# A change to a kernel

A Trainium2 kernel in Tile. Each change is traced through the code before it is run; then its result is given, and at the end why.

## The inputs

From the reference program:

~~~python
D_MODEL = 2048
BATCH = 1
SEQ = 256
DEPTH = 1
HEAD_DIM = 128
N_FOX = 6
N_SB = 6
N_MEM = 4
N_MEM_TOK = 256
D_FF = 5632
CONV_W = 3
BLOCK_Q = 128
N_BRANCH = 3
EPS = 1e-6
FOX_W = N_FOX * HEAD_DIM
SB_W = N_SB * HEAD_DIM
MEM_W = N_MEM * HEAD_DIM
IN_COLS = 3 * FOX_W + N_FOX + 3 * SB_W + MEM_W + N_BRANCH * D_MODEL
kernel_name = 'fox_stickbreak_memory_gated_hybrid'
_drawn_inputs = setup_inputs
def setup_inputs(seed: int = 0) -> dict:
    key = jax.random.key(seed)
    ks = jax.random.split(key, 24)
    f32 = jnp.float32
    nrm = lambda k, shape, fan_in: jax.random.normal(k, shape, f32) * (fan_in ** -0.5)
    gain = lambda k, shape: 1.0 + 0.05 * jax.random.normal(k, shape, f32)
    x = jax.random.normal(ks[0], (BATCH, SEQ, D_MODEL), f32)
    mem = jax.random.normal(ks[1], (BATCH, N_MEM_TOK, D_MODEL), f32)
    b_forget = (jnp.linspace(1.0, 6.0, N_FOX, dtype=f32)[None, :]
                + 0.1 * jax.random.normal(ks[4], (DEPTH, N_FOX), f32))
    return {
        'x': x,
        'mem': mem,
        'g_mix': gain(ks[2], (DEPTH, D_MODEL)),
        'w_in': nrm(ks[3], (DEPTH, D_MODEL, IN_COLS), D_MODEL),
        'b_forget': b_forget,
        'g_q_fox': gain(ks[5], (DEPTH, HEAD_DIM)),
        'g_k_fox': gain(ks[6], (DEPTH, HEAD_DIM)),
        'g_mem': gain(ks[7], (DEPTH, D_MODEL)),
        'w_mem_kv': nrm(ks[8], (DEPTH, D_MODEL, 2 * MEM_W), D_MODEL),
        'g_q_mem': gain(ks[9], (DEPTH, HEAD_DIM)),
        'g_k_mem': gain(ks[10], (DEPTH, HEAD_DIM)),
        'w_br_fox': nrm(ks[11], (DEPTH, FOX_W, D_MODEL), FOX_W),
        'w_br_sb': nrm(ks[12], (DEPTH, SB_W, D_MODEL), SB_W),
        'w_br_mem': nrm(ks[13], (DEPTH, MEM_W, D_MODEL), MEM_W),
        'b_gate': 0.01 * jax.random.normal(ks[14], (DEPTH, N_BRANCH, D_MODEL), f32),
        'w_out': nrm(ks[15], (DEPTH, D_MODEL, D_MODEL), D_MODEL),
        'g_ffn': gain(ks[16], (DEPTH, D_MODEL)),
        'w_up': nrm(ks[17], (DEPTH, D_MODEL, 2 * D_FF), D_MODEL),
        'conv_w': nrm(ks[18], (DEPTH, CONV_W, 2 * D_FF), CONV_W),
        'conv_b': 0.01 * jax.random.normal(ks[19], (DEPTH, 2 * D_FF), f32),
        'w_down': nrm(ks[20], (DEPTH, D_FF, D_MODEL), D_FF),
    }
def setup_inputs(seed=0):
    import zlib
    import numpy as np
    out = dict(_drawn_inputs(seed))
    spreads = {}
    factors = {'g_q_fox': 6.513,
     'g_k_fox': 7.273,
     'g_mem': 8.0,
     'g_q_mem': 8.0,
     'g_k_mem': 8.0,
     'b_gate': 8.0,
     'conv_b': 29.339,
     'g_ffn': 5.923}
    for name, (base, spread) in spreads.items():
        noise = np.random.default_rng([zlib.crc32(name.encode()), seed]).standard_normal(out[name].shape)
        drawn = base * np.exp(spread * noise) if base else spread * noise
        out[name] = __import__('jax').numpy.asarray(drawn.astype(out[name].dtype))
    for name, factor in factors.items():
        out[name] = (out[name] * factor).astype(out[name].dtype)
    return out
~~~

## The kernel

This version passes the check below. Parts that the changes do not touch are left out, as marked.

~~~python
from collections import deque
from contextlib import ExitStack
import concourse.bass as bass
import concourse.tile as tile
from concourse import mybir
from concourse.masks import make_identity
from concourse._compat import with_exitstack
F32 = mybir.dt.float32
F32R = mybir.dt.float32r
AF = mybir.ActivationFunctionType
ALU = mybir.AluOpType
AX = mybir.AxisListType
P = 128
S = 256
NT = S // P
D = 2048
KT = D // P
HD = 128
N_FOX, N_SB, N_MEM = 6, 6, 4
FOX_W, SB_W, MEM_W = N_FOX * HD, N_SB * HD, N_MEM * HD
D_FF = 5632
FT = D_FF // P
EPS = 1e-6
SCALE = HD ** -0.5
NEG = -3.0e38
C_LOGIT = 3 * FOX_W
C_SB = C_LOGIT + N_FOX
C_MQ = C_SB + 3 * SB_W
C_GATE = C_MQ + MEM_W
PIECE = 1024
WBUFS = 4
SBUFS = 4
BLOCKS = 14
WINDOW = 2
PLANS = ("eeeee" + "se" * 5 + "sse" + "s" + "eee", "e" + "sse" * 4 + "ssse" + "sssee")
ALL_FOUR = {(0, 6), (0, 7)} | {(1, p) for p in range(14) if p not in (4, 6, 8, 11)}
AHEAD = 2
GATE_PLANS = (("e" * 8, "essessee", "essessee"), ("eeesssee", "essessee", "essessee"))
GATE_SEVENS = 4
EARLY = (
# ... lines 41 to 43 left out
EARLY_AT = (4, 9, 14, 20, 26, 32, 38, 50, 56, 62, 68, 74, 80, 92, 94)
OUT_PLANS = ("eeesssee", "eessseee")
OUT_SEVENS = 3
NSEVEN = tuple(plan.count("s") for plan in PLANS)
@with_exitstack
# ... lines 49 to 73 left out
):
    nc = tc.nc
    nc.scalar.preload_act_table_set("natural_log_exp_and_others")
    cst = ctx.enter_context(tc.tile_pool(name="cst", bufs=1))
    wp = ctx.enter_context(tc.tile_pool(name="wp", bufs=WBUFS))
    xt_pool = ctx.enter_context(tc.tile_pool(name="xt_pool", bufs=1))
    sm = ctx.enter_context(tc.tile_pool(name="sm", bufs=4))
    idle = cst.tile([P, 384], mybir.dt.bfloat16, name="idle")
    nc.vector.memset(idle, 0.0)
    sm_pad = sm.tile([P, 160], F32, tag="pad", bufs=1, name="sm_pad")
    nc.gpsimd.memset(sm_pad, 0.0)
    ppx = ctx.enter_context(ExitStack())
    pp = ppx.enter_context(tc.tile_pool(name="pp", bufs=8, space=bass.MemoryType.PSUM))
    xrs = ctx.enter_context(ExitStack())
    xrp = xrs.enter_context(tc.tile_pool(name="xrp", bufs=1, side="right", reuse_waits="tile"))
    dram = ctx.enter_context(tc.tile_pool(name="dram", bufs=1, space=bass.MemoryType.DRAM))
    pp2 = []
    def bank(name):
        if pp2:
            return two_banks(name)[:, 0]
        return pp.tile([P, 512], F32, tag="bank", name=name)
    spare = bank("spare")
    def keep_busy(n):
        for _ in range(n):
            tc.keep_in_program_order(
                nc.tensor.matmul(spare[:, :384], lhsT=idle[:, :P], rhs=idle, start=True, stop=True)
            )
    waiting, active, window = deque(), [], [WINDOW]
    def later(gen):
        waiting.append(gen)
    def tick():
        if not pinned[0]:
            more_sums()
        while waiting and len(active) < window[0]:
            active.append([waiting.popleft(), 0])
        for a in list(active):
            if a[1] > 0:
                a[1] -= 1
                continue
            try:
                a[1] = next(a[0]) or 0
            except StopIteration:
                active.remove(a)
    issued = set()
    extras, early, since = [], list(EARLY), [0]
    def more_sums():
        since[0] += 1
        if since[0] in EARLY_AT:
            extras.append([early_sum(*early.pop(0)), 0])
        for a in list(extras):
            if a[1] > 0:
                a[1] -= 1
                continue
            try:
                a[1] = next(a[0]) or 0
            except StopIteration:
                extras.remove(a)
    def until(*names):
        while not issued.issuperset(names):
            yield
    def finish():
        while waiting or active:
            tick()
    pinned, in_order = [True], [False]
    def pin(ins):
        if pinned[0]:
            tc.keep_in_program_order(ins)
    def piece(src, a, n, name):
        raw = wp.tile([P, PIECE], F32, tag="raw", name=f"raw_{name}")
        hi = wp.tile([P, PIECE], F32R, tag="hi", bufs=SBUFS, name=f"hi_{name}")
        lo = wp.tile([P, PIECE], F32R, tag="lo", bufs=SBUFS, name=f"lo_{name}")
        m = a * n
        load = nc.sync.dma_start(raw[:, :m].rearrange("p (a n) -> p a n", a=a), src)
# ... lines 147 to 153 left out
        )
    def passes(o, xk, t, wh, wl, first, last):
        xh = xk[:, t * P : (t + 1) * P]
        xl = xk[:, S + t * P : S + (t + 1) * P]
        nc.tensor.matmul(o, lhsT=xh, rhs=wh, start=first, stop=False)
        nc.tensor.matmul(o, lhsT=xl, rhs=wh, start=False, stop=False)
        nc.tensor.matmul(o, lhsT=xh, rhs=wl, start=False, stop=last)
    def product(x_of, w, nk, n0, n, name):
        ps = [bank(f"{name}_{t}") for t in range(NT)]
        wv = w.rearrange("(k p) n -> p k n", p=P)
# ... lines 164 to 173 left out
    def split_to(dst, src):
        nc.scalar.copy(dst[:, :S], src)
        nc.vector.tensor_tensor(dst[:, S:], src, dst[:, :S].bitcast(F32), ALU.subtract)
# ... lines 177 to 201 left out
    ident = cst.tile([P, P], F32, name="ident")
    make_identity(nc, ident)
    xres = xrp.tile([P, NT, D], F32, name="xres")
    xv = x[0].rearrange("(t p) d -> p t d", p=P)
    mv = mem[0].rearrange("(t p) d -> p t d", p=P)
    memres = xt_pool.tile([P, NT, D], F32, tag="xt", name="memres")
    def load_rows(q, srcs, name):
        n = sum(r for _, r in srcs)
        rows = cst.tile([n, P], F32, name=f"rows_{name}")
        at_row = 0
        for src, r in srcs:
            q.dma_start(rows[at_row : at_row + r, :], src)
            at_row += r
        return rows
    def to_columns(rows, dst, name):
        n = rows.shape[0]
        ps = bank(f"cols_{name}")
        nc.tensor.transpose(ps[:, :n], rows, ident[:n, :n])
        pin(nc.vector.tensor_copy(dst, ps[:, :n]))
    tiles_of = lambda g: g.rearrange("(k p) -> k p", p=P)
    def mem_piece(k):
        pin(nc.sync.dma_start(memres[:, :, k * P : (k + 2) * P], mv[:, :, k * P : (k + 2) * P]))
    rows_mem = load_rows(nc.scalar, [(tiles_of(g_mem[0]), KT)], "mem")
    mem_piece(0)
    bfor = cst.tile([P, N_FOX], F32, name="bfor")
    ones = cst.tile([P, P], F32, name="ones")
    nc.gpsimd.memset(ones, 1.0)
    upto = cst.tile([P, P], F32, name="upto")
# ... lines 230 to 232 left out
    after = cst.tile([P, P], F32, name="after")
    nc.gpsimd.affine_select(
        after, ones, pattern=[[-1, P]], compare_op=ALU.is_gt, fill=0.0, base=0, channel_multiplier=1
    )
    qscale = cst.tile([P, 1], F32, name="qscale")
    nc.vector.memset(qscale, SCALE)
    keep_busy(7)
    gmem_c = cst.tile([P, KT], F32, name="gmem_c")
    to_columns(rows_mem, gmem_c, "mem")
    gmix_c = cst.tile([P, 2 * KT + 4], F32, name="gmix_c")
# ... lines 243 to 245 left out
    gh = cst.tile([P, 4], F32, name="gh")
    taps = cst.tile([P, 4, 2 * FT], F32, name="taps")
# ... lines 248 to 266 left out
    def rsqrt_mean(dst, ss, n, count, name):
        a = sm.tile([P, 16], F32, tag="nwa", name=f"nwa_{name}")
        t = sm.tile([P, 16], F32, tag="nwt", name=f"nwt_{name}")
        y = sm.tile([P, 16], F32, tag="nwy", name=f"nwy_{name}")
        a, t, y = a[:, :n], t[:, :n], y[:, :n]
        nc.vector.tensor_scalar(a, ss, 1.0 / count, EPS, ALU.mult, ALU.add)
        nc.scalar.activation(t, a, AF.Ln)
        nc.scalar.activation(y, t, AF.Exp, scale=-0.5)
        nc.vector.tensor_tensor(t, y, y, ALU.mult)
        nc.vector.scalar_tensor_tensor(t, t, -0.5, a, ALU.mult, ALU.mult)
        nc.vector.scalar_tensor_tensor(dst, t, 1.5, y, ALU.add, ALU.mult)
    def square_part(ss, src, n, name):
        for t in range(NT):
            junk = sm.tile([P, 512], F32, tag="junk", bufs=2, name=f"junk_{name}_{t}_{n}")
            tc.keep_in_program_order(
                nc.scalar.activation(
                    junk, src[:, t, n * 512 : (n + 1) * 512], AF.Square, accum_out=ss[:, t, n : n + 1]
                )
            )
    def row_rstd(dst, ss, name):
        tot = sm.tile([P, NT], F32, tag="tot", name=f"tot_{name}")
        nc.vector.tensor_reduce(tot, ss, AX.X, ALU.add)
        rsqrt_mean(dst, tot, NT, D, name)
    rstd = cst.tile([P, NT], F32, name="rstd")
    rstd_m = cst.tile([P, NT], F32, name="rstd_m")
    rstd_f = cst.tile([P, NT], F32, name="rstd_f")
    ssm = cst.tile([P, NT, 4], F32, name="ssm")
    ssx = cst.tile([P, NT, 4], F32, name="ssx")
    ssf = cst.tile([P, NT, 4], F32, name="ssf")
    mix = ctx.enter_context(ExitStack())
    op = mix.enter_context(tc.tile_pool(name="op", bufs=1))
    bp = mix.enter_context(tc.tile_pool(name="bp", bufs=BLOCKS))
    gp = mix.enter_context(tc.tile_pool(name="gp", bufs=4))
    def block(name, dt=F32):
        return bp.tile([P, 1024], dt, tag="blk", name=name)
# ... lines 302 to 304 left out
    def early_sum(nn, b, p):
# ... lines 306 to 314 left out
        add = lambda o, i: nc.vector.tensor_tensor(o, o, i, ALU.add)
# ... lines 316 to 320 left out
        sums_of[nn, b, p] = [dram.tile([P, PIECE], F32, name=f"T{j}_{name}") for j in range(2)]
# ... lines 322 to 326 left out
    def heads_of(b):
        return b.rearrange("p (h s) -> p h s", h=4)
    def rows_of(b):
        return b.rearrange("p (t n) -> p t n", t=NT)
    def plain_heads(ps, rs, name):
        y = rows_of(block(f"y_{name}"))
        for t in range(NT):
            nc.scalar.activation(y[:, t], ps[t], AF.Copy, scale=rs[:, t : t + 1])
        return y
    def norm_heads(ps, rs, name):
        y = plain_heads(ps, rs, name)
        ss = sm.tile([P, NT * 4], F32, tag="hss", name=f"hss_{name}")
        for t in range(NT):
            sq = sm.tile([P, 512], F32, tag="junk", bufs=2, name=f"sq_{name}_{t}")
# ... lines 341 to 344 left out
        r = sm.tile([P, NT * 4], F32, tag="hr", name=f"hr_{name}")
# ... lines 346 to 370 left out
    memT = op.tile([P, KT, 2 * S], F32R, tag="ot", name="memT")
    def x_piece(k):
        pin(nc.sync.dma_start(xres[:, :, k * P : (k + 2) * P], xv[:, :, k * P : (k + 2) * P]))
    def x_squares():
        for j in range(4):
            square_part(ssx, xres, j, "x")
            yield
        row_rstd(rstd, ssx, "x")
    kv = [[bank(f"kv_{c}_{t}") for t in range(NT)] for c in range(2)]
    kvw = w_mem_kv[0].rearrange("(k p) n -> p k n", p=P)
    def kv_part(k, c, wh, wl):
        for t in range(NT):
            passes(kv[c][t], memT[:, k], t, wh, wl, k == 0, k == KT - 1)
    kvp = {}
    def kv_half(k, c):
        wh, wl = piece(kvw[:, k : k + 1, c * 512 : (c + 1) * 512], 1, 512, f"kv{k}_{c}")
        kvp[k, c] = wh[:, 0], wl[:, 0]
    def kv_whole(k):
        wh, wl = piece(kvw[:, k : k + 1, :], 1, 1024, f"kv{k}")
        for c in range(2):
            cols = slice(c * 512, (c + 1) * 512)
            kvp[k, c] = wh[:, 0, cols], wl[:, 0, cols]
# ... lines 393 to 397 left out
    for k in range(KT):
# ... lines 399 to 418 left out
        if k == 9:
            row_rstd(rstd_m, ssm, "m")
            xT = xt_pool.tile([P, KT, 2 * S], F32R, tag="xt", name="xT")
# ... lines 422 to 436 left out
    oT = op.tile([P, N_FOX + N_SB + N_MEM, 2 * S], F32R, tag="ot", name="oT")
    def softmax_rows(dst, src, name):
        nm = sm.tile([P, 1], F32, tag="nm", name=f"nm_{name}")
        nc.vector.tensor_reduce(nm, src, AX.X, ALU.max, negate=True)
        rs = sm.tile([P, 1], F32, tag="rs", name=f"rs_{name}")
        nc.scalar.activation(dst, src, AF.Exp, bias=nm, accum_out=rs)
        nc.vector.reciprocal(rs, rs)
        nc.vector.tensor_scalar(dst, dst, rs, None, ALU.mult)
    def weighted(pT, v, h, oh, o):
        c = slice((h % 4) * HD, (h % 4 + 1) * HD)
        vh = v[h // 4]
        nc.tensor.matmul(o[:, :S], lhsT=vh[:, 0, c], rhs=pT[:, :S], start=True, stop=False)
        nc.tensor.matmul(o[:, P:S], lhsT=vh[:, 1, c], rhs=pT[:, S : S + P], start=False, stop=True)
        split_to(oT[:, oh, :], o[:, :S])
    ps = proj(C_MQ, MEM_W, "mq")
    finish()
    keep = tc.keep_in_program_order
    xrs.close()
    gx = ctx.enter_context(ExitStack())
    gxp = gx.enter_context(tc.tile_pool(name="gx", bufs=1, side="right", reuse_waits="tile"))
    rbc = cst.tile([P, S], F32, name="rbc")
    nrstd = cst.tile([P, NT], F32, name="nrstd")
    FS3, FS1, FS2, FS4 = range(4)
    xf = [gxp.tile([P, 4, 2, P], F32R, name=f"xf{p}") for p in range(GATE_SEVENS)]
    def x_forms(p):
        flat = xT[:, 2 * p : 2 * p + 3].rearrange("p k s -> p (k s)").bitcast(F32)
        v = flat[:, :1024].rearrange("p (k l t q) -> p k l t q", k=2, l=2, t=NT)
        d = sm.tile([P, 512], F32, tag="junk", bufs=2, name=f"xd_{p}").rearrange("p (f l q) -> p f l q", f=2, l=2)
        r = block(f"xfr_{p}")[:, :512].rearrange("p (f q) -> p f q", f=4)
        g = rbc.rearrange("p (k q) -> p k q", k=2)
        two = flat[:, : 2 * 640].rearrange("p (a b) -> p a b", b=640)[:, :, :512]
        two = two.rearrange("p a (l t q) -> p a l t q", l=2, t=NT)[:, :, :, 0]
        tt = nc.vector.tensor_tensor
# ... lines 470 to 523 left out
    fl = cst.tile([P, NT, N_FOX], F32, name="fl")
# ... lines 525 to 529 left out
    lf = cst.tile([P, NT, N_FOX], F32, name="lf")
    ab = cst.tile([P, NT, N_FOX], F32, name="ab")
    cq = cst.tile([P, NT, N_FOX], F32, name="cq")
# ... lines 533 to 536 left out
    def running_sums():
        yield 2
        cps = bank("cps")
        nc.tensor.matmul(cps[:, :N_FOX], lhsT=upto, rhs=lf[:, 0], start=True, stop=True)
        nc.tensor.matmul(cps[:, 8 : 8 + N_FOX], lhsT=ones, rhs=lf[:, 0], start=True, stop=False)
        nc.tensor.matmul(cps[:, 8 : 8 + N_FOX], lhsT=upto, rhs=lf[:, 1], start=False, stop=True)
        nc.vector.tensor_copy(cq[:, 0], cps[:, :N_FOX])
        nc.vector.tensor_copy(cq[:, 1], cps[:, 8 : 8 + N_FOX])
        issued.add("sums")
    def fox_head(h):
# ... lines 547 to 555 left out
        A = bank(f"fa_{h}")
        B = bank(f"fb_{h}")
# ... lines 558 to 590 left out
    def diagonal(a):
        for c in (0, S):
            nc.gpsimd.affine_select(
                a[:, c : c + P], a[:, c : c + P], pattern=[[1, P]], compare_op=ALU.is_gt,
                fill=0.0, base=0, channel_multiplier=-1,
            )
    def sb_head(h):
# ... lines 598 to 601 left out
        Z = bank(f"z_{h}")
# ... lines 603 to 650 left out
    def load_1k(src, name):
        at = ring[0][turns[0] % len(ring[0])]
        turns[0] += 1
        if at == "w":
            raw = wp.tile([P, PIECE], F32, tag="raw", name=name)
        else:
            raw = block(name)
        keep(nc.sync.dma_start(raw[:, : src.shape[1]], src))
        return raw
    def halves(src, name):
        n = src.shape[1]
        hi = wp.tile([P, PIECE], F32R, tag="hi", bufs=SBUFS, name=f"hi_{name}")
        lo = wp.tile([P, PIECE], F32R, tag="lo", bufs=SBUFS, name=f"lo_{name}")
        pin(nc.scalar.copy(hi[:, :n], src))
        pin(nc.vector.tensor_tensor(lo[:, :n], src, hi[:, :n].bitcast(F32), ALU.subtract))
        return [(hi[:, i : i + 512], lo[:, i : i + 512]) for i in range(0, n, 512)]
    def triple(o, a, w, first=False, last=False):
        nc.tensor.matmul(o, lhsT=a[0], rhs=w[0], start=first, stop=False)
        nc.tensor.matmul(o, lhsT=a[1], rhs=w[0], start=False, stop=False)
        nc.tensor.matmul(o, lhsT=a[0], rhs=w[1], start=False, stop=last)
    def x_of(k, t):
        return xT[:, k, t * P : (t + 1) * P], xT[:, k, S + t * P : S + (t + 1) * P]
    def xf_of(p, f):
        return xf[p][:, f, 0], xf[p][:, f, 1]
    def by_eight(p, src, X, name, first, last, A):
        w = {}
        def make(k):
            def prep():
                w[k] = halves(load_1k(src(k), f"raw_{name}_{k}"), f"{name}_{k}")
            return prep
        def use(k):
            def run():
                if first and k == 2 * p:
                    X.extend(bank(f"{name}_x{i}") for i in range(4))
                for t in range(NT):
                    for n in range(2):
                        triple(X[2 * t + n], A(k, t), w[k][n], first and k == 2 * p)
            return run
        def close():
            for t in range(NT):
                for n in range(2):
                    for k in (2 * p, 2 * p + 1):
                        triple(X[2 * t + n], A(k, t), w[k][n], last=k == 2 * p + 1)
        k0, k1 = 2 * p, 2 * p + 1
        return [(make(k0), (lambda: None) if last else use(k0)), (make(k1), close if last else use(k1))]
    def by_seven(p, src, X, Y, name, first, last, A, F, sums=None):
        k0, k1 = 2 * p, 2 * p + 1
        w, raw = {}, {}
        add = lambda o, i: keep(nc.vector.tensor_tensor(o, o, i, ALU.add))
        def p0():
            raw[0] = load_1k(src(k0)[:, :512] if sums else src(k0), f"raw_{name}_{k0}")
            (w["00"],) = halves(raw[0][:, :512], f"{name}_{k0}")
        def p1():
            raw[1] = load_1k(src(k1), f"raw_{name}_{k1}")
            w["10"], w["11"] = halves(raw[1], f"{name}_{k1}")
            if sums:
                for j in range(2):
                    raw[j] = load_1k(sums[j], f"raw_{name}_{p}t{j}")
                return
            add(raw[0][:, :512], raw[0][:, 512:])
            add(raw[0][:, 512:], raw[1][:, 512:])
            add(raw[1][:, 512:], raw[0][:, :512])
            add(raw[1][:, :512], raw[1][:, 512:])
        def p2():
            w["T1"], w["T3"] = halves(raw[0], f"{name}_{p}t13")
        def p3():
            w["T4"], w["T2"] = halves(raw[1], f"{name}_{p}t42")
        def u0():
            if first:
                Y.extend(bank(f"{name}_y{i}") for i in range(4))
            triple(Y[0], A(k0, 0), w["00"], first, last)
        def u1():
            triple(X[0], A(k1, 0), w["10"])
            triple(X[1], F(p, FS4), w["11"])
        def u2():
            triple(Y[2], F(p, FS1), w["T1"], first, last)
            triple(Y[3], F(p, FS3), w["T3"], first, last)
        def u3():
            triple(Y[1], F(p, FS2), w["T2"], first, last)
            triple(X[2], A(k1, 1), w["T4"])
# ... lines 731 to 733 left out
    def behind(n, do):
        todo_at.setdefault(n, []).append(do)
    def gate_block(nn, b, plan, alone):
        name = f"g{nn}_{b}"
        src = lambda k: wv_in[:, k, C_GATE + b * D + nn * PIECE : C_GATE + b * D + (nn + 1) * PIECE]
        X, Y, bgs, gs = [], [], [], []
        s, ns = 0, plan.count("s")
        straight = list(range(KT // 2 - 1, ns - 1, -1))
# ... lines 742 to 744 left out
        tt = lambda o, i, c: pin(nc.vector.tensor_tensor(o, i, c, ALU.add))
        def bias():
            for n in range(2):
                n0 = nn * PIECE + n * 512
                bg = gp.tile([P, 512], F32, tag="bg", name=f"bg_{name}_{n}")
                keep(nc.sync.dma_start(bg, b_gate[0, b, n0 : n0 + 512].partition_broadcast(P)))
                bgs.append(bg)
        def gather():
            gs.extend(rows_of(block(f"{name}_{n}")) for n in range(2))
            e, f = (sm.tile([P, 512], F32, tag="junk", bufs=2, name=f"{c}_{name}") for c in "ef")
            pin(nc.scalar.copy(e, Y[0]))
            stt(gs[0][:, 0], Y[0], rs(0), bgs[0], ALU.add)
            tt(e, e, Y[1])
            yield
            tt(f, e, Y[2])
            tt(e, e, Y[3])
            stt(gs[1][:, 0], f, nr(0), bgs[1], ALU.add)
            yield
            stt(gs[0][:, 1], e, rs(1), bgs[0], ALU.add)
            tt(e, e, Y[2])
            stt(gs[1][:, 1], e, nr(1), bgs[1], ALU.add)
        def evict():
            if not ns:
                gs.extend(rows_of(block(f"{name}_{n}")) for n in range(2))
            for t in range(NT):
                for n in range(2):
                    stt(gs[n][:, t], X[2 * t + n], rs(t), gs[n][:, t] if ns else bgs[n], ALU.add)
            gates[nn, b] = gs
        def curve(n):
            g = gates[nn, b][n]
            pin(nc.scalar.activation(g, g, AF.Sigmoid))
# ... lines 776 to 791 left out
    def run_gates():
        for prep, _ in g_steps[:AHEAD]:
            prep()
        for i, (_, use) in enumerate(g_steps):
            if i + AHEAD < len(g_steps):
                g_steps[i + AHEAD][0]()
            use()
            for f in todo_at.pop(i, []):
                f()
            tick()
        assert not todo_at
        g_steps.clear()
    def first_pin():
        pinned[0] = True
    def more_raws():
        ring[0], turns[0] = "wbwbwbw", 0
# ... lines 808 to 835 left out
        tt = nc.vector.tensor_tensor
# ... lines 837 to 845 left out
    for nn in range(2):
# ... lines 847 to 853 left out
        if nn == 1:
            gx.close()
            xrs2 = ctx.enter_context(ExitStack())
            xrp2 = xrs2.enter_context(tc.tile_pool(name="xrp2", bufs=1, side="right", reuse_waits="tile"))
            xres = xrp2.tile([P, NT, D], F32, name="xagain")
# ... lines 859 to 878 left out
    hT = xt_pool.tile([P, KT, 2 * S], F32R, tag="xt", name="hT")
    rb = sm.tile([P, 512], F32, tag="junk", bufs=2, name="rb")[:, :S].rearrange("p (t s) -> p t s", t=NT)
# ... lines 881 to 896 left out
    xkeep = [dram.tile([P, NT, 512], F32, name=f"xkeep{n}") for n in range(4)]
    def m_of(k, t):
        a = mT[k // 2][:, k % 2]
        return a[:, t * P : (t + 1) * P], a[:, S + t * P : S + (t + 1) * P]
    def mf_of(p, f):
        return mf[p][:, f, 0], mf[p][:, f, 1]
    def out_block(nn, plan):
        name = f"o{nn}"
        src = lambda k: wv_out[:, k, nn * PIECE : (nn + 1) * PIECE]
        X, Y = [], []
        s, ns = 0, plan.count("s")
        straight = list(range(ns, KT // 2))
        xr = lambda t, n: xres[:, t, nn * PIECE + n * 512 : nn * PIECE + (n + 1) * 512]
        tt = lambda o, a, b, op=ALU.add: keep(nc.vector.tensor_tensor(o, a, b, op))
        e, f = [], []
        def part(j):
            if j == 0:
                e.append(sm.tile([P, 512], F32, tag="junk", bufs=2, name=f"e_{name}"))
                f.append(sm.tile([P, 512], F32, tag="junk", bufs=2, name=f"f_{name}"))
# ... lines 916 to 926 left out
        def results():
            for n in range(2):
                for t in range(NT):
                    tt(xr(t, n), xr(t, n), X[2 * t + n])
            for n in range(2 * nn, 2 * nn + 2):
                nc.gpsimd.dma_start(xkeep[n], xres[:, :, n * 512 : (n + 1) * 512])
                later(hidden_T(n))
# ... lines 934 to 954 left out
    pp2.append(pp2x.enter_context(tc.tile_pool(name="pp2", bufs=4, space=bass.MemoryType.PSUM, reuse_waits="tile")))
    def two_banks(name):
        return pp2[0].tile([P, 2, 512], F32, tag="pair", name=name)
    ff = ctx.enter_context(tc.tile_pool(name="ff", bufs=1, reuse_waits="tile"))
    aT = ff.tile([P, FT, 2 * S], F32R, name="aT")
# ... lines 960 to 964 left out
    def conv_pool():
        assert not waiting and not active
        xrs2.close()
        sp = side.enter_context(tc.tile_pool(name="sp", bufs=2, reuse_waits="tile"))
        cp = uv.enter_context(tc.tile_pool(name="cp", bufs=4, side="right", reuse_waits="tile"))
        us = [cp.tile([P, 2, S + 2], F32, bufs=1, name=f"u{i}") for i in range(2)]
        for u in us:
            nc.vector.memset(u[:, :, 0:2], 0.0)
        cps.extend((cp, us, sp))
    def scratch(name):
        return sm.tile([P, 512], F32, tag="junk", bufs=2, name=name).rearrange("p (i s) -> p i s", i=2)
    def conv(ps, f, s):
        cp, us, _ = cps
        u = us[f // 2 % 2]
        taps_of = lambda j, i: taps[:, j, s * FT + f + i : s * FT + f + i + 1]
        tail = f >= FT - 4 and s == 1
        cr = scratch(f"cr_{f}_{s}")
        nc.scalar.copy(cr, ps[:, :, S:])
        nc.vector.tensor_tensor(cr, cr, ps[:, :, :S], ALU.add)
        nc.vector.tensor_tensor(u[:, :, 2:], cr, rbc.unsqueeze(1).to_broadcast([P, 2, S]), ALU.mult)
        if tail:
            yield
        y = cp.tile([P, 2, S], F32, tag="y", name=f"y_{f}_{s}")
# ... lines 988 to 996 left out
        if s == 0:
            nc.scalar.activation(y, y, AF.Silu)
            ys[f] = y
        else:
            g = ys.pop(f)
            nc.vector.tensor_tensor(g, g, y, ALU.mult)
            if tail:
                yield
            a = aT[:, f : f + 2]
            nc.scalar.copy(a[:, :, :S], g)
            if tail:
                yield
            nc.vector.tensor_tensor(a[:, :, S:], g, a[:, :, :S].bitcast(F32), ALU.subtract)
            ended.append(f)
    ended = []
    made = {}
    asked = [(0, p) for p in range(NSEVEN[0])] + [(1, p) for p in range(NSEVEN[1])]
    def weight_sums(nb, p):
        n0 = nb * PIECE
        r = [
            cps[2].tile([P, 2, 512], F32, tag=f"r{j}", bufs=1 + j, name=f"r{j}_{nb}_{p}") for j in range(2)
        ]
        for j, n in ((1, 1), (1, 0), (0, 1), (0, 0)):
            tc.keep_in_program_order(
                nc.sync.dma_start(r[j][:, n], dv[:, 2 * p + j, n0 + n * 512 : n0 + (n + 1) * 512])
            )
            yield 1
        yield 1
        add = lambda o, i: tc.keep_in_program_order(nc.vector.tensor_tensor(o, o, i, ALU.add))
        four = (nb, p) in ALL_FOUR
        add(r[0][:, 0], r[0][:, 1])
        if four:
            add(r[0][:, 1], r[1][:, 1])
        yield 1
        add(r[1][:, 1], r[0][:, 0])
        add(r[1][:, 0], r[1][:, 1])
        made[nb, p] = [dram.tile([P, PIECE], F32, name=f"T{j}_{nb}_{p}") for j in range(1 + four)]
        if four:
            nc.gpsimd.dma_start(made[nb, p][1], r[0].rearrange("p b n -> p (b n)"))
        yield 1
        nc.gpsimd.dma_start(made[nb, p][0], r[1].rearrange("p b n -> p (b n)"))
    adding, n_ticks = [], [0]
    def add_on():
        for a in list(adding):
            if a[1] > 1:
                a[1] -= 1
                continue
            try:
                a[1] = next(a[0])
            except StopIteration:
                adding.remove(a)
    for f0 in range(0, FT, 4):
        for s in range(2):
            pairs = [two_banks(f"u{f0 + i}_{s}") for i in (0, 2)]
            c0 = s * D_FF + f0 * P
            for k in range(0, KT, 2):
                hi, lo = piece(upv[:, k : k + 2, c0 : c0 + 512], 2, 512, f"u{f0}_{s}_{k}")
                for j in range(2):
                    first, last = k + j == 0, k + j == KT - 1
                    for i, part in ((0, hi), (1, hi), (0, lo), (1, lo), (2, hi), (3, hi), (2, lo), (3, lo)):
                        ps = pairs[i // 2][:, i % 2]
                        c = slice(i * P, (i + 1) * P)
                        if part is hi:
                            nc.tensor.matmul(ps, lhsT=hi[:, j, c], rhs=hT[:, k + j, :], start=first, stop=False)
                        else:
                            nc.tensor.matmul(ps[:, :S], lhsT=lo[:, j, c], rhs=hT[:, k + j, :S], start=False, stop=last)
                n_ticks[0] += 1
                if asked and n_ticks[0] > 8 and n_ticks[0] % 7 == 2:
                    adding.append([weight_sums(*asked.pop(0)), 0])
                add_on()
                tick()
            if not cps:
                conv_pool()
            for i in (0, 2):
                later(conv(pairs[i // 2], f0 + i, s))
    assert not asked
    while adding:
        add_on()
    dn = []
    def down_pool():
        if not dn:
            assert len(cps) == 3 and len(ended) == FT // 2
            uv.close()
            side.close()
            dn.append(ctx.enter_context(tc.tile_pool(name="dn", bufs=4, side="right", reuse_waits="tile")))
        return dn[0]
    keep = tc.keep_in_program_order
    ov = out[0].rearrange("(t p) d -> p t d", p=P)
    FS3, FS1, FS2, FS4 = range(4)
    sf = xt_pool.tile([P, 10, 3, 2, P], F32R, tag="xt", name="sf")
    def pieces_at(p):
        return aT[:, 2 * p : 2 * p + 2]
    def pieces_of(p):
        return pieces_at(p).rearrange("p k (l t q) -> p k l t q", l=2, t=NT)
    def form_of(p, f):
        if f == FS4:
            return pieces_of(p)[:, 0, :, 1]
        if p < 10:
            return sf[:, p, f]
        return pieces_at(31 - p).rearrange("p k (f l q) -> p (k f) l q", f=2, l=2)[:, f]
    def forms(p):
        flat = aT[:, 2 * p : 2 * p + 3].rearrange("p k s -> p (k s)").bitcast(F32)
        v = flat[:, :1024].rearrange("p (k l t q) -> p k l t q", k=2, l=2, t=NT)
        d = sm.tile([P, 512], F32, tag="junk", bufs=2, name=f"fd_{p}").rearrange("p (f l q) -> p f l q", f=2, l=2)
        r = down_pool().tile([P, 512], F32, tag="fr", bufs=1, name=f"fr_{p}").rearrange("p (f q) -> p f q", f=4)
        g = rbc.rearrange("p (k q) -> p k q", k=2)
        two = flat[:, : 2 * 640].rearrange("p (a b) -> p a b", b=640)[:, :, :512]
        two = two.rearrange("p a (l t q) -> p a l t q", l=2, t=NT)[:, :, :, 0]
        tt = nc.vector.tensor_tensor
        keep(tt(d, two, v[:, 0, :, 1].unsqueeze(1).to_broadcast([P, 2, 2, P]), ALU.subtract))
        keep(tt(g, v[:, :, 0, 0], v[:, :, 1, 0], ALU.add))
        keep(tt(r[:, :2], d[:, :, 0], d[:, :, 1], ALU.add))
        keep(nc.vector.scalar_tensor_tensor(r[:, FS2], r[:, FS1], -1.0, g[:, 0], ALU.mult, ALU.subtract))
        keep(tt(r[:, FS4], r[:, FS2], g[:, 1], ALU.add))
        yield
        to = sf[:, p] if p < 10 else form_of(p, slice(0, 3))
        last = form_of(p, FS4)
        keep(nc.scalar.copy(to[:, :, 0], r[:, :3]))
        keep(nc.scalar.copy(last[:, 0], r[:, FS4]))
        yield
        keep(tt(to[:, :, 1], r[:, :3], to[:, :, 0].bitcast(F32), ALU.subtract))
        keep(tt(last[:, 1], r[:, FS4], last[:, 0].bitcast(F32), ALU.subtract))
    turn = [0]
    def buffer(name):
        turn[0] += 1
        if turn[0] > 10 and turn[0] % 3 == 0:
            return down_pool().tile([P, PIECE], F32, tag="more", bufs=2, name=name)
        return wp.tile([P, PIECE], F32, tag="raw", name=name)
    def load(src, name):
        raw = buffer(f"raw_{name}")
        keep(nc.sync.dma_start(raw[:, : src.shape[1]], src))
        return raw
    def parts(src, name):
        n = src.shape[1]
        hi = wp.tile([P, PIECE], F32R, tag="hi", bufs=SBUFS, name=f"hi_{name}")
        lo = wp.tile([P, PIECE], F32R, tag="lo", bufs=SBUFS, name=f"lo_{name}")
        keep(nc.scalar.copy(hi[:, :n], src))
        keep(nc.vector.tensor_tensor(lo[:, :n], src, hi[:, :n].bitcast(F32), ALU.subtract))
        return [(hi[:, i : i + 512], lo[:, i : i + 512]) for i in range(0, n, 512)]
    def three(o, ah, al, w, first=False, last=False):
        nc.tensor.matmul(o, lhsT=ah, rhs=w[0], start=first, stop=False)
        nc.tensor.matmul(o, lhsT=al, rhs=w[0], start=False, stop=False)
        nc.tensor.matmul(o, lhsT=ah, rhs=w[1], start=False, stop=last)
    def a_of(k, t):
        a = aT[:, k]
        return a[:, t * P : (t + 1) * P], a[:, S + t * P : S + (t + 1) * P]
    def f_of(p, f):
        to = form_of(p, f)
        return to[:, 0], to[:, 1]
    steps = []
    def eight(p, n0, X, first, last):
        w = {}
        def make(k):
            def prep():
                w[k] = parts(load(dv[:, k, n0 : n0 + PIECE], f"d{n0}_{k}"), f"d{n0}_{k}")
            return prep
        def use(k):
            def run():
                for t in range(NT):
                    for n in range(2):
                        three(X()[t][n], *a_of(k, t), w[k][n], first and k == 2 * p)
            return run
        def close():
            for t in range(NT):
                for n in range(2):
                    for k in (2 * p, 2 * p + 1):
                        three(X()[t][n], *a_of(k, t), w[k][n], last=k == 2 * p + 1)
        k0, k1 = 2 * p, 2 * p + 1
        steps.append((make(k0), (lambda: None) if last else use(k0)))
        steps.append((make(k1), close if last else use(k1)))
    def seven(p, n0, X, Y, first, last):
        k0, k1 = 2 * p, 2 * p + 1
        name = f"{n0}_{p}"
        w, raw = {}, {}
        four = (n0 // PIECE, p) in ALL_FOUR
        def p0():
            n = 512 if four else PIECE
            raw[0] = load(dv[:, k0, n0 : n0 + n], f"s{n0}_{k0}")
            (w["00"],) = parts(raw[0][:, :512], f"s{n0}_{k0}")
        def p1():
            raw[1] = load(dv[:, k1, n0 : n0 + PIECE], f"s{n0}_{k1}")
            w["10"], w["11"] = parts(raw[1], f"s{n0}_{k1}")
        def p2():
            raw[2] = load(made[n0 // PIECE, p][0], f"t{name}")
            raw[3] = down_pool().tile([P, PIECE], F32, tag="t13", bufs=2, name=f"t13_{name}")
            if four:
                keep(nc.sync.dma_start(raw[3], made[n0 // PIECE, p][1]))
            else:
                keep(nc.vector.tensor_tensor(raw[3][:, :512], raw[0][:, :512], raw[0][:, 512:], ALU.add))
                keep(nc.vector.tensor_tensor(raw[3][:, 512:], raw[0][:, 512:], raw[1][:, 512:], ALU.add))
            w["T4"], w["T2"] = parts(raw[2], f"t42_{name}")
        def p3():
            w["T1"], w["T3"] = parts(raw[3], f"t13_{name}")
        def u0():
            three(Y()[0], *a_of(k0, 0), w["00"], first, last)
        def u1():
            three(X()[0][0], *a_of(k1, 0), w["10"])
            three(X()[0][1], *f_of(p, FS4), w["11"])
        def u2():
            three(Y()[1], *f_of(p, FS2), w["T2"], first, last)
            three(X()[1][0], *a_of(k1, 1), w["T4"])
        def u3():
            three(Y()[2], *f_of(p, FS1), w["T1"], first, last)
            three(Y()[3], *f_of(p, FS3), w["T3"], first, last)
        steps.extend(((p0, u0), (p1, u1), (p2, u2), (p3, u3)))
    xrows = {}
    def residual(nb):
        for t in range(NT):
            for n in range(2):
                xrows[nb, t, n] = down_pool().tile([P, 512], F32, tag="xr", name=f"xr_{nb}_{t}_{n}")
                nc.gpsimd.dma_start(xrows[nb, t, n], xkeep[2 * nb + n][:, t])
    def gather(nb, Y):
        yield 2
        xr = lambda t, n: xrows[nb, t, n]
        e, f = (sm.tile([P, 512], F32, tag="junk", bufs=2, name=f"{c}_{nb}") for c in "ef")
        tt = nc.vector.tensor_tensor
        keep(nc.scalar.copy(e, Y[0]))
        keep(tt(xr(0, 0), xr(0, 0), Y[0], ALU.add))
        keep(tt(e, e, Y[1], ALU.add))
        yield
        keep(tt(f, e, Y[2], ALU.add))
        keep(tt(e, e, Y[3], ALU.add))
        keep(tt(xr(0, 1), xr(0, 1), f, ALU.subtract))
        yield
        keep(tt(xr(1, 0), xr(1, 0), e, ALU.add))
        keep(tt(e, e, Y[2], ALU.add))
        keep(tt(xr(1, 1), xr(1, 1), e, ALU.subtract))
    banks = {}
    def start(nb):
        if nb == 0:
            pairs = [two_banks(f"d{nb}_{i}") for i in range(4)]
            b = [pair[:, i] for pair in pairs for i in range(2)]
        else:
            pp2x.close()
            pp3 = ctx.enter_context(tc.tile_pool(name="pp3", bufs=8, space=bass.MemoryType.PSUM, reuse_waits="tile"))
            b = [pp3.tile([P, 512], F32, tag="bank", name=f"d{nb}_{i}") for i in range(8)]
            for i in (4, 5, 6):
                keep(nc.vector.memset(b[i][:, :1], 0.0))
        banks[nb] = [[b[2 * t + n] for n in range(2)] for t in range(NT)], b[4:]
    def results(nb):
        for t in range(NT):
            for n in range(2):
                parts_ = 2 if (nb, t, n) == (1, 1, 1) else 1
                for i in range(parts_):
                    w = 512 // parts_
                    oc = slice(i * w, (i + 1) * w)
                    xc = slice(nb * PIECE + n * 512 + i * w, nb * PIECE + n * 512 + (i + 1) * w)
                    xr = xrows[nb, t, n][:, oc]
                    keep(nc.vector.tensor_tensor(xr, xr, banks[nb][0][t][n][:, oc], ALU.add))
                    (nc.scalar if nb else nc.gpsimd).dma_start(ov[:, t, xc], xr)
    formed = 0
    after_step = {}
    def at(n, do):
        after_step.setdefault(n, []).append(do)
    for nb, plan in enumerate(PLANS):
        n0 = nb * PIECE
        ns, s = plan.count("s"), 0
        X, Y = (lambda nb=nb: banks[nb][0]), (lambda nb=nb: banks[nb][1])
        straight = list(range(FT // 2 - 1, ns - 1, -1)) if nb else list(range(ns, FT // 2))
        n_done = 0
        if nb == 0:
            at(-1, lambda: start(0))
        for i, c in enumerate(plan):
            if c == "s":
                seven(s, n0, X, Y, s == 0, s == ns - 1)
                s += 1
                if s == ns:
                    at(len(steps) - 1, lambda nb=nb: later(gather(nb, banks[nb][1])))
            else:
                eight(straight.pop(0), n0, X, i == 0, i == len(plan) - 1)
                n_done += 1
                if n_done == 4:
                    at(len(steps) - 1, lambda nb=nb: residual(nb))
                if formed < ns and n_done >= 4 - 3 * nb:
                    at(len(steps) - 2, lambda p=formed: later(forms(p)))
                    formed += 1
        assert s == ns and not straight and formed >= ns
        at(len(steps) - 1, finish)
        at(len(steps) - 1, lambda nb=nb: results(nb))
        if nb == 0:
            at(len(steps) - 1, lambda: start(1))
    window[0] = 4
    for f in after_step.pop(-1):
        f()
    for prep, _ in steps[:AHEAD]:
        prep()
    for i, (_, use) in enumerate(steps):
        if i + AHEAD < len(steps):
            steps[i + AHEAD][0]()
        use()
        todo = after_step.pop(i, [])
# ... lines 1288 to 1291 left out
_INS = [
# ... lines 1293 to 1295 left out
_OUTS = [((1, 256, 2048), 'float32')]
def kernel(**inputs):
# ... lines 1298 to 1304 left out
    for name in _INS:
        a = _np.ascontiguousarray(inputs[name])
        arrays[f"in_{name}_dram"] = a
        args.append(nc.dram_tensor(f"in_{name}_dram", a.shape, _mybir.dt.from_np(a.dtype), kind="ExternalInput").ap())
    for i, (shape, dtype) in enumerate(_OUTS):
        dt = _mybir.dt.from_np(_np.dtype(dtype))
        args.append(nc.dram_tensor(f"out_{i}_dram", shape, dt, kind="ExternalOutput").ap())
# ... lines 1312 to 1317 left out
~~~

## The check

Each version is built for the chip and then run in the instruction-level simulator with its race detector on. The run must end, and the outputs must be finite and agree with the reference within bounds. A version can fail by a data race, a semaphore race, a deadlock, NaN or inf, wrong values, a read of memory that it has not written, or a refusal by the build. The simulator fills memory that was never written with NaN and refuses most reads of bytes that still belong to an earlier tile. Tile gives a tile its slot at its first write; tiles of one tag take their slots in the order in which the code first writes them, while other ready work may be reordered; a deadlock over slots is found when the kernel is built.

## Change 1, to the kernel above

~~~diff
--- before.py
+++ after.py
@@ -32,8 +32,8 @@
 SBUFS = 4
 BLOCKS = 14
 WINDOW = 2
-PLANS = ("eeeee" + "se" * 5 + "sse" + "s" + "eee", "e" + "sse" * 4 + "ssse" + "sssee")
-ALL_FOUR = {(0, 6), (0, 7)} | {(1, p) for p in range(14) if p not in (4, 6, 8, 11)}
+PLANS = ("eee" + "sse" * 5 + "e" + "eee", "e" + "ssse" * 4 + "sss" + "ee")
+OWN = {(0, 1), (0, 3), (0, 5), (0, 7), (0, 9), (1, 3), (1, 7), (1, 11)}
 AHEAD = 2
 GATE_PLANS = (("e" * 8, "essessee", "essessee"), ("eeesssee", "essessee", "essessee"))
 GATE_SEVENS = 4
@@ -45,6 +45,7 @@
 OUT_PLANS = ("eeesssee", "eessseee")
 OUT_SEVENS = 3
 NSEVEN = tuple(plan.count("s") for plan in PLANS)
+NFORM = max(NSEVEN)
 @with_exitstack
 def hybrid_block(
     ctx: ExitStack,
@@ -1008,9 +1009,23 @@
                 yield
             nc.vector.tensor_tensor(a[:, :, S:], g, a[:, :, :S].bitcast(F32), ALU.subtract)
             ended.append(f)
+            if f // 2 < NFORM:
+                yield 1
+                unsplit_forms(f // 2, g, y)
+    FS3, FS1, FS2, FS4 = range(4)
+    rforms = {}
+    def unsplit_forms(p, g, y):
+        v = g.rearrange("p k (t q) -> p (k t) q", t=NT)
+        r = y.rearrange("p k (t q) -> p (k t) q", t=NT)
+        tt = nc.vector.tensor_tensor
+        tt(r[:, :2], v[:, 0:4:3], v[:, 1:2].to_broadcast([P, 2, P]), ALU.subtract)
+        nc.vector.scalar_tensor_tensor(r[:, FS2], r[:, FS1], -1.0, v[:, 0], ALU.mult, ALU.subtract)
+        tt(r[:, FS4], r[:, FS2], v[:, 2], ALU.add)
+        rforms[p] = dram.tile([P, 512], F32, name=f"rform{p}")
+        nc.gpsimd.dma_start(rforms[p], y.rearrange("p k s -> p (k s)"))
     ended = []
     made = {}
-    asked = [(0, p) for p in range(NSEVEN[0])] + [(1, p) for p in range(NSEVEN[1])]
+    asked = [(nb, p) for nb in range(2) for p in range(NSEVEN[nb]) if (nb, p) not in OWN]
     def weight_sums(nb, p):
         n0 = nb * PIECE
         r = [
@@ -1023,16 +1038,13 @@
             yield 1
         yield 1
         add = lambda o, i: tc.keep_in_program_order(nc.vector.tensor_tensor(o, o, i, ALU.add))
-        four = (nb, p) in ALL_FOUR
         add(r[0][:, 0], r[0][:, 1])
-        if four:
-            add(r[0][:, 1], r[1][:, 1])
+        add(r[0][:, 1], r[1][:, 1])
         yield 1
         add(r[1][:, 1], r[0][:, 0])
         add(r[1][:, 0], r[1][:, 1])
-        made[nb, p] = [dram.tile([P, PIECE], F32, name=f"T{j}_{nb}_{p}") for j in range(1 + four)]
-        if four:
-            nc.gpsimd.dma_start(made[nb, p][1], r[0].rearrange("p b n -> p (b n)"))
+        made[nb, p] = [dram.tile([P, PIECE], F32, name=f"T{j}_{nb}_{p}") for j in range(2)]
+        nc.gpsimd.dma_start(made[nb, p][1], r[0].rearrange("p b n -> p (b n)"))
         yield 1
         nc.gpsimd.dma_start(made[nb, p][0], r[1].rearrange("p b n -> p (b n)"))
     adding, n_ticks = [], [0]
@@ -1061,7 +1073,7 @@
                         else:
                             nc.tensor.matmul(ps[:, :S], lhsT=lo[:, j, c], rhs=hT[:, k + j, :S], start=False, stop=last)
                 n_ticks[0] += 1
-                if asked and n_ticks[0] > 8 and n_ticks[0] % 7 == 2:
+                if asked and n_ticks[0] > 8 and n_ticks[0] % 9 == 2:
                     adding.append([weight_sums(*asked.pop(0)), 0])
                 add_on()
                 tick()
@@ -1082,7 +1094,6 @@
         return dn[0]
     keep = tc.keep_in_program_order
     ov = out[0].rearrange("(t p) d -> p t d", p=P)
-    FS3, FS1, FS2, FS4 = range(4)
     sf = xt_pool.tile([P, 10, 3, 2, P], F32R, tag="xt", name="sf")
     def pieces_at(p):
         return aT[:, 2 * p : 2 * p + 2]
@@ -1091,36 +1102,23 @@
     def form_of(p, f):
         if f == FS4:
             return pieces_of(p)[:, 0, :, 1]
-        if p < 10:
-            return sf[:, p, f]
-        return pieces_at(31 - p).rearrange("p k (f l q) -> p (k f) l q", f=2, l=2)[:, f]
+        return sf[:, p % 10, f]
     def forms(p):
-        flat = aT[:, 2 * p : 2 * p + 3].rearrange("p k s -> p (k s)").bitcast(F32)
-        v = flat[:, :1024].rearrange("p (k l t q) -> p k l t q", k=2, l=2, t=NT)
-        d = sm.tile([P, 512], F32, tag="junk", bufs=2, name=f"fd_{p}").rearrange("p (f l q) -> p f l q", f=2, l=2)
-        r = down_pool().tile([P, 512], F32, tag="fr", bufs=1, name=f"fr_{p}").rearrange("p (f q) -> p f q", f=4)
-        g = rbc.rearrange("p (k q) -> p k q", k=2)
-        two = flat[:, : 2 * 640].rearrange("p (a b) -> p a b", b=640)[:, :, :512]
-        two = two.rearrange("p a (l t q) -> p a l t q", l=2, t=NT)[:, :, :, 0]
-        tt = nc.vector.tensor_tensor
-        keep(tt(d, two, v[:, 0, :, 1].unsqueeze(1).to_broadcast([P, 2, 2, P]), ALU.subtract))
-        keep(tt(g, v[:, :, 0, 0], v[:, :, 1, 0], ALU.add))
-        keep(tt(r[:, :2], d[:, :, 0], d[:, :, 1], ALU.add))
-        keep(nc.vector.scalar_tensor_tensor(r[:, FS2], r[:, FS1], -1.0, g[:, 0], ALU.mult, ALU.subtract))
-        keep(tt(r[:, FS4], r[:, FS2], g[:, 1], ALU.add))
-        yield
-        to = sf[:, p] if p < 10 else form_of(p, slice(0, 3))
-        last = form_of(p, FS4)
+        r = sm.tile([P, 512], F32, tag="junk", bufs=2, name=f"fr_{p}").rearrange("p (f q) -> p f q", f=4)
+        keep(nc.gpsimd.dma_start(r.rearrange("p f q -> p (f q)"), rforms[p]))
+        yield 3
+        to, last = form_of(p, slice(0, 3)), form_of(p, FS4)
         keep(nc.scalar.copy(to[:, :, 0], r[:, :3]))
         keep(nc.scalar.copy(last[:, 0], r[:, FS4]))
         yield
-        keep(tt(to[:, :, 1], r[:, :3], to[:, :, 0].bitcast(F32), ALU.subtract))
-        keep(tt(last[:, 1], r[:, FS4], last[:, 0].bitcast(F32), ALU.subtract))
+        keep(nc.vector.tensor_tensor(to[:, :, 1], r[:, :3], to[:, :, 0].bitcast(F32), ALU.subtract))
+        keep(nc.vector.tensor_tensor(last[:, 1], r[:, FS4], last[:, 0].bitcast(F32), ALU.subtract))
+        issued.add(f"forms{p}")
     turn = [0]
     def buffer(name):
         turn[0] += 1
-        if turn[0] > 10 and turn[0] % 3 == 0:
-            return down_pool().tile([P, PIECE], F32, tag="more", bufs=2, name=name)
+        if turn[0] > 10 and turn[0] % 2 == 0:
+            return down_pool().tile([P, PIECE], F32, tag="more", bufs=4, name=name)
         return wp.tile([P, PIECE], F32, tag="raw", name=name)
     def load(src, name):
         raw = buffer(f"raw_{name}")
@@ -1168,28 +1166,31 @@
         k0, k1 = 2 * p, 2 * p + 1
         name = f"{n0}_{p}"
         w, raw = {}, {}
-        four = (n0 // PIECE, p) in ALL_FOUR
+        own = (n0 // PIECE, p) in OWN
+        add = lambda o, i: keep(nc.vector.tensor_tensor(o, o, i, ALU.add))
         def p0():
-            n = 512 if four else PIECE
+            n = PIECE if own else 512
             raw[0] = load(dv[:, k0, n0 : n0 + n], f"s{n0}_{k0}")
             (w["00"],) = parts(raw[0][:, :512], f"s{n0}_{k0}")
         def p1():
             raw[1] = load(dv[:, k1, n0 : n0 + PIECE], f"s{n0}_{k1}")
             w["10"], w["11"] = parts(raw[1], f"s{n0}_{k1}")
+            if own:
+                add(raw[0][:, :512], raw[0][:, 512:])
+                add(raw[0][:, 512:], raw[1][:, 512:])
+                add(raw[1][:, 512:], raw[0][:, :512])
+                add(raw[1][:, :512], raw[1][:, 512:])
         def p2():
-            raw[2] = load(made[n0 // PIECE, p][0], f"t{name}")
-            raw[3] = down_pool().tile([P, PIECE], F32, tag="t13", bufs=2, name=f"t13_{name}")
-            if four:
-                keep(nc.sync.dma_start(raw[3], made[n0 // PIECE, p][1]))
-            else:
-                keep(nc.vector.tensor_tensor(raw[3][:, :512], raw[0][:, :512], raw[0][:, 512:], ALU.add))
-                keep(nc.vector.tensor_tensor(raw[3][:, 512:], raw[0][:, 512:], raw[1][:, 512:], ALU.add))
-            w["T4"], w["T2"] = parts(raw[2], f"t42_{name}")
+            if not own:
+                raw[1] = load(made[n0 // PIECE, p][0], f"t{name}")
+                raw[0] = load(made[n0 // PIECE, p][1], f"t13_{name}")
+            w["T4"], w["T2"] = parts(raw[1], f"t42_{name}")
         def p3():
-            w["T1"], w["T3"] = parts(raw[3], f"t13_{name}")
+            w["T1"], w["T3"] = parts(raw[0], f"t13_{name}")
         def u0():
             three(Y()[0], *a_of(k0, 0), w["00"], first, last)
         def u1():
+            assert f"forms{p}" in issued
             three(X()[0][0], *a_of(k1, 0), w["10"])
             three(X()[0][1], *f_of(p, FS4), w["11"])
         def u2():
@@ -1244,7 +1245,6 @@
                     xr = xrows[nb, t, n][:, oc]
                     keep(nc.vector.tensor_tensor(xr, xr, banks[nb][0][t][n][:, oc], ALU.add))
                     (nc.scalar if nb else nc.gpsimd).dma_start(ov[:, t, xc], xr)
-    formed = 0
     after_step = {}
     def at(n, do):
         after_step.setdefault(n, []).append(do)
@@ -1256,9 +1256,13 @@
         n_done = 0
         if nb == 0:
             at(-1, lambda: start(0))
+            for p in range(10):
+                at(p + 1, lambda p=p: later(forms(p)))
         for i, c in enumerate(plan):
             if c == "s":
                 seven(s, n0, X, Y, s == 0, s == ns - 1)
+                if nb and s + 10 < NFORM:
+                    at(len(steps), lambda p=s + 10: later(forms(p)))
                 s += 1
                 if s == ns:
                     at(len(steps) - 1, lambda nb=nb: later(gather(nb, banks[nb][1])))
@@ -1267,10 +1271,7 @@
                 n_done += 1
                 if n_done == 4:
                     at(len(steps) - 1, lambda nb=nb: residual(nb))
-                if formed < ns and n_done >= 4 - 3 * nb:
-                    at(len(steps) - 2, lambda p=formed: later(forms(p)))
-                    formed += 1
-        assert s == ns and not straight and formed >= ns
+        assert s == ns and not straight
         at(len(steps) - 1, finish)
         at(len(steps) - 1, lambda nb=nb: results(nb))
         if nb == 0:
~~~

### Trace

1. The diff, hunk by hunk.
- `PLANS` and `OWN` replace the old plans and `ALL_FOUR`; `NFORM = max(NSEVEN)`.
- `conv` gains `yield 1` and `unsplit_forms`, which rewrites `y` (tag "y", 4 slots) and stores it in a new DRAM tile `rforms[p]`.
- `asked` drops the `OWN` pairs. `weight_sums` always makes two DRAM tiles, and its period goes from 7 to 9 ticks.
- `form_of` uses `sf[:, p % 10, f]`. `forms` loads a "junk" tile (2 slots) on gpsimd instead of computing.
- `buffer`: "more" gets 4 slots and is taken on even turns. Tags "fr" and "t13" vanish.
- `seven`: own pairs add in place, others load both sums. An assert on `issued` is added.
- The scheduling of forms changes.

2. Counts. Plan 0 has 10 s and 3+5+1+3 = 12 e, so 22 = FT/2. Plan 1 has 12+3 = 15 s and 1+4+2 = 7 e, also 22. NFORM is 15. Straight pieces are 10..21 in block 0 and 21..15 in block 1: 12 and 7. These agree with the e counts.

3. Is the algebra of `unsplit_forms` the old one? `v` indexes 0=(k0,t0), 1=(k0,t1), 2=(k1,t0), 3=(k1,t1). `v[:, 0:4:3]` picks 0 and 3, so FS3 = v0−v1 and FS1 = v3−v1. The old `two` started its second entry at 640 = 512+128, which is (k1,t1): the same forms. FS2 = −FS1−v0 and FS4 = FS2+v2 match `g[:, 0]` and `g[:, 1]`. Outputs go to `y`, whose value was consumed by `tensor_tensor(g, g, y, ALU.mult)`. No instruction reads a range of `y` that it also writes. The operands are SBUF F32 from partition 0, so no quadrant mismatch arises on VectorE.

4. Are g and y still alive after `yield 1`? Each pass has 8 ticks, and the extra part comes two ticks after the product. The tag "y" cycles through y_f0_0, y_f0+2_0, y_f0_1, y_f0+2_1. The next tile, y_f0+4_0, is first written after another 8 ticks, past the store's place in the code. All tiles are Tile's, so the slot release covers the DMA read. The last formed piece is f=28 (f//2 = 14), far before the tail at f≥40 and before `uv.close()`.

5. `weight_sums`: 25−8 = 17 pairs. Triggers are at ticks 11, 20, ..., and the 17th is 11+144 = 155 ≤ 176, so `assert not asked` holds. One generator takes loads at ticks 0..3, adds at 5, adds and a store at 6, and a store at 7. The next begins at 9, so "r0" with one slot never needs a later store. Sums: r0 = (T1,T3), r1 = (T4,T2). `made[..][0]` is r1 and goes to raw[1]; `made[..][1]` is r0 and goes to raw[0]. p2 and p3 name them accordingly.

6. Own pairs. The adds give raw[0] = (T1,T3): k0n0+k0n1, then k0n1+k1n1. They give raw[1] = (T4,T2): k1n1+T1 on the right, then k1n0+T2 on the left. The splits for "00", "10" and "11" read the tiles earlier in code, and the in-place adds are write-after-read on tracked tiles. p0 loads the full PIECE when `own`, so `raw[0][:, 512:]` is written. A non-own pair loads 512 columns and splits only 512.

7. Raw slots. An own pair holds raw[0] from p0 to p3, and only raw[1] is allocated between. "raw" and "more" have 4 slots each, so no allocation needs a release that comes later in code. Space: "more" grows by 8 KiB, "t13" gives back 8 KiB and "fr" 2 KiB. The total shrinks.

8. The "junk" tag in `forms`. A form writes its tile at tick T, copies it at T+4 and subtracts at T+5. In block 0 forms are queued at steps 1..10 with `window[0] = 4`. Can the third form's load wait for ever for one of two slots? Taking one tick per step after the queued work and ignoring the tail convs, form 0 runs 1..6, form 1 runs 2..7 and form 2 starts at 3. Form 2's load then waits for form 0's subtract, which stands later in the code.
The waiting instruction is on the gpsimd queue. Form 0's copies are on ScalarE and its subtracts on VectorE. In code, form 0's copies and subtracts precede form 2's, and neither needs form 2's load. The preps between them use "raw", "hi" and "lo". Hence no cycle, provided `keep_in_program_order` orders each engine's own stream. If it chained all engines together, form 2's load would stand before form 0's copies and block them: a slot deadlock. The printed lines do not define that call. The Trainium skill's architecture page says each engine has its own instruction stream, and the chain per stream is the natural reading. This remains the open risk.

9. Do the tail convs join the cycle? conv 40 and 42 (s=1) occupy two of four window places in the first ticks and may use scratch. Their instructions are not kept, and forms 0 and 1 do not depend on them, so they only delay. `down_pool` is first needed at turn 12. Preps 0..5 make 6 turns, p0, p1 and p2 of pair 0 make 10, and pair 1 makes 11 and 12 at prep 11, issued at i=9. The convs need a handful of ticks, though part of conv is left out.

10. The assert. Step 6 begins pair 0, so u1 is step 7. Form 0 ends at tick 6 if step 1's tick follows the queued work, so the margin is one tick. The lines holding that tick are left out; a tick ahead of the queued work would end it at 7, too late. Pair 1's u1 is step 11 against tick 7. Pair 2's is 17 against about 8 to 10. Later forms queue behind the window: form 4 starts at about 7, form 8 at about 13 and form 9 at about 14, ending about 19, while pair 9 is far later.

11. Block 1 starts at step 64. Pair 0 takes 66..69, and form 10 is queued at 70, after the reads of sf[0]. Form 14 is queued at 88, after pair 4 (84..87). Pair 10's u1 is 113 and pair 14's is later, so all forms are ready. FS4 overwrites (k0,t1) of aT for 10..14 only after block 0 finished its eights over them. Block 1's eights cover 15..21. Overlap of junk here is at most two.

12. First writers. `rforms[p]` is stored for p = 0..14 before any load of it, and DRAM tiles are tracked as `made` is. sf rows 0..9 are written before use, and sf's slot comes from hT, whose matmuls are all earlier in code. Residual runs at the fourth e in both blocks, before each gather; gather(0) has ended by `finish`.

13. Weighing. The arithmetic, names, slots and space close. The riskiest new access is form 2's gpsimd load into "junk" while two forms hold it. It is closed by the copies and subtracts standing on other engines, `keep(nc.scalar.copy(to[:, :, 0], r[:, :3]))`, ahead of form 2's own. The remaining doubts are a cross-engine ordering (a build deadlock) and the one-tick margin of the assert. The forecast is that it passes, with deadlock the nearest alternative.

Verdict before the run: it passes the check (chance of passing: 62 in 100).

### Result

The version passed the check. It also gave the right result on a Trainium2 chip.

## Why change 1 passed

A near version deadlocked:

~~~text
DeadlockException: Deadlock detected!
Tile fr_1_12050 (needed by I-12053, InstTensorTensor from kernel.py::1108) is waiting for a slot of tag 'fr' of pool 'dn' (bufs=1); all of that tag's slots are held by fr_0_11999.
Tile xr_1_0_0_13327 (needed by I-13328, InstDMACopy from kernel.py::1207) is waiting for a slot of tag 'xr' of pool 'dn' (bufs=4); all of that tag's slots are held by xr_0_0_0_12023, xr_0_0_1_12025, xr_0_1_0_12027, xr_0_1_1_12029.
Tile raw_s0_4_12221 (needed by I-12222, InstDMACopy from kernel.py::1127) is waiting for a slot of tag 'more' of pool 'dn' (bufs=2); all of that tag's slots are held by raw_d0_27_12114, raw_t0_1_12171.
[cut]
~~~

From that version to this one (the hunks that bear on the fault; 8 others are left out):

~~~diff
--- before.py
+++ after.py
@@ -33,6 +33,6 @@
 BLOCKS = 14
 WINDOW = 2
-PLANS = ("eeeee" + "se" * 5 + "sse" + "s" + "eee", "e" + "sse" * 4 + "ssse" + "sssee")
-ALL_FOUR = {(0, 6), (0, 7)} | {(1, p) for p in range(14) if p not in (4, 6, 8, 11)}
+PLANS = ("eee" + "sse" * 5 + "e" + "eee", "e" + "ssse" * 4 + "sss" + "ee")
+OWN = {(0, 1), (0, 3), (0, 5), (0, 7), (0, 9), (1, 3), (1, 7), (1, 11)}
 AHEAD = 2
 GATE_PLANS = (("e" * 8, "essessee", "essessee"), ("eeesssee", "essessee", "essessee"))
@@ -1009,7 +1010,21 @@
             nc.vector.tensor_tensor(a[:, :, S:], g, a[:, :, :S].bitcast(F32), ALU.subtract)
             ended.append(f)
+            if f // 2 < NFORM:
+                yield 1
+                unsplit_forms(f // 2, g, y)
+    FS3, FS1, FS2, FS4 = range(4)
+    rforms = {}
+    def unsplit_forms(p, g, y):
+        v = g.rearrange("p k (t q) -> p (k t) q", t=NT)
+        r = y.rearrange("p k (t q) -> p (k t) q", t=NT)
+        tt = nc.vector.tensor_tensor
+        tt(r[:, :2], v[:, 0:4:3], v[:, 1:2].to_broadcast([P, 2, P]), ALU.subtract)
+        nc.vector.scalar_tensor_tensor(r[:, FS2], r[:, FS1], -1.0, v[:, 0], ALU.mult, ALU.subtract)
+        tt(r[:, FS4], r[:, FS2], v[:, 2], ALU.add)
+        rforms[p] = dram.tile([P, 512], F32, name=f"rform{p}")
+        nc.gpsimd.dma_start(rforms[p], y.rearrange("p k s -> p (k s)"))
     ended = []
     made = {}
-    asked = [(0, p) for p in range(NSEVEN[0])] + [(1, p) for p in range(NSEVEN[1])]
+    asked = [(nb, p) for nb in range(2) for p in range(NSEVEN[nb]) if (nb, p) not in OWN]
     def weight_sums(nb, p):
         n0 = nb * PIECE
@@ -1092,34 +1103,21 @@
         if f == FS4:
             return pieces_of(p)[:, 0, :, 1]
-        if p < 10:
-            return sf[:, p, f]
-        return pieces_at(31 - p).rearrange("p k (f l q) -> p (k f) l q", f=2, l=2)[:, f]
+        return sf[:, p % 10, f]
     def forms(p):
-        flat = aT[:, 2 * p : 2 * p + 3].rearrange("p k s -> p (k s)").bitcast(F32)
-        v = flat[:, :1024].rearrange("p (k l t q) -> p k l t q", k=2, l=2, t=NT)
-        d = sm.tile([P, 512], F32, tag="junk", bufs=2, name=f"fd_{p}").rearrange("p (f l q) -> p f l q", f=2, l=2)
-        r = down_pool().tile([P, 512], F32, tag="fr", bufs=1, name=f"fr_{p}").rearrange("p (f q) -> p f q", f=4)
-        g = rbc.rearrange("p (k q) -> p k q", k=2)
-        two = flat[:, : 2 * 640].rearrange("p (a b) -> p a b", b=640)[:, :, :512]
-        two = two.rearrange("p a (l t q) -> p a l t q", l=2, t=NT)[:, :, :, 0]
-        tt = nc.gpsimd.tensor_tensor
-        keep(tt(d, two, v[:, 0, :, 1].unsqueeze(1).to_broadcast([P, 2, 2, P]), ALU.subtract))
-        keep(tt(g, v[:, :, 0, 0], v[:, :, 1, 0], ALU.add))
-        keep(tt(r[:, :2], d[:, :, 0], d[:, :, 1], ALU.add))
-        keep(tt(r[:, FS2], r[:, FS1], g[:, 0], ALU.add))
-        keep(tt(r[:, FS4], g[:, 1], r[:, FS2], ALU.subtract))
+        r = sm.tile([P, 512], F32, tag="junk", bufs=2, name=f"fr_{p}").rearrange("p (f q) -> p f q", f=4)
+        keep(nc.gpsimd.dma_start(r.rearrange("p f q -> p (f q)"), rforms[p]))
         yield 3
-        to = sf[:, p] if p < 10 else form_of(p, slice(0, 3))
-        last = form_of(p, FS4)
+        to, last = form_of(p, slice(0, 3)), form_of(p, FS4)
         keep(nc.scalar.copy(to[:, :, 0], r[:, :3]))
         keep(nc.scalar.copy(last[:, 0], r[:, FS4]))
         yield
-        keep(tt(to[:, :, 1], r[:, :3], to[:, :, 0].bitcast(F32), ALU.subtract))
-        keep(tt(last[:, 1], r[:, FS4], last[:, 0].bitcast(F32), ALU.subtract))
+        keep(nc.vector.tensor_tensor(to[:, :, 1], r[:, :3], to[:, :, 0].bitcast(F32), ALU.subtract))
+        keep(nc.vector.tensor_tensor(last[:, 1], r[:, FS4], last[:, 0].bitcast(F32), ALU.subtract))
+        issued.add(f"forms{p}")
     turn = [0]
     def buffer(name):
         turn[0] += 1
-        if turn[0] > 10 and turn[0] % 3 == 0:
-            return down_pool().tile([P, PIECE], F32, tag="more", bufs=2, name=name)
+        if turn[0] > 10 and turn[0] % 2 == 0:
+            return down_pool().tile([P, PIECE], F32, tag="more", bufs=4, name=name)
         return wp.tile([P, PIECE], F32, tag="raw", name=name)
     def load(src, name):
@@ -1257,7 +1257,11 @@
         if nb == 0:
             at(-1, lambda: start(0))
+            for p in range(10):
+                at(p + 1, lambda p=p: later(forms(p)))
         for i, c in enumerate(plan):
             if c == "s":
                 seven(s, n0, X, Y, s == 0, s == ns - 1)
+                if nb and s + 10 < NFORM:
+                    at(len(steps), lambda p=s + 10: later(forms(p)))
                 s += 1
                 if s == ns:
@@ -1268,8 +1272,5 @@
                 if n_done == 4:
                     at(len(steps) - 1, lambda nb=nb: residual(nb))
-                if formed < ns and n_done >= 4 - 3 * nb:
-                    at(len(steps) - 2, lambda p=formed: later(forms(p)))
-                    formed += 1
-        assert s == ns and not straight and formed >= ns
+        assert s == ns and not straight
         at(len(steps) - 1, finish)
         at(len(steps) - 1, lambda nb=nb: results(nb))
~~~

The tightest place is the slot behind `forms`. Up to four forms (`window[0] = 4`) overlap there while their tag has two slots.

In the near version `r` had tag "fr" with `bufs=1`, and `tt = nc.gpsimd.tensor_tensor` did both the first sums and the last subtracts. Under its plan "eeeee", forms 0 and 1 were queued two steps apart. `yield 3` put form 0's subtracts five ticks after its start, so form 1's write of "fr" came earlier in the kept gpsimd order than the subtracts that free fr_0. The message names that wait: fr_1_12050, needed by I-12053 InstTensorTensor, with the slot held by fr_0_11999. Its "xr" and "more" lines are likely consequences.

The new `forms` keeps `yield 3` and queues a form every step, so a third form's load comes before an earlier form's subtracts in code (form 2's before form 0's, if the tail convs do not hold it back). But only `nc.gpsimd.dma_start(r...)` waits on the gpsimd queue. The readers are `nc.scalar.copy` and `nc.vector.tensor_tensor`, which can finish and free the "junk" slot. The sums moved to `unsplit_forms`, with its result in `rforms`.

The deciding rule comes from code and message: a slot wait must not stand ahead, on one ordered engine, of the access that frees that slot. The old kernel, with its sums and subtracts on VectorE and its copies on ScalarE, had bare `yield`, so form 0 ended before form 1 wrote.

The trace in hindsight. The forecast was right. Step 8 decided it: load at T, copies at T+4, subtracts at T+5, and the freeing instructions on engines other than the waiting load's. Step 9's "forms 0 and 1 do not depend on them" holds for data only: conv's `scratch` takes the same two "junk" slots, so the forms may wait for it. Its open doubt, that `keep_in_program_order` might chain all engines, is settled for this build by the pass: under such a chain a third form's load would block the accesses that free its slot. Step 10's one-tick margin is settled too, since the assert did not fire; that step rested on the left-out lines after `todo = after_step.pop(i, [])`. Step 9 rested partly on conv's left-out lines. Step 8's reading of one ordered stream per engine was an inference, and the result fits it.

To carry over. When staged generators overlap and their stage delays or engines change, count the tiles alive at once against the tag's slots. Then check whether the write that waits for a slot precedes, on the same kept engine order, the access that frees it.
